# A change to a kernel

A Trainium2 kernel in Tile for eight cores. Each change is traced through the code before it is run; then its result is given, and at the end why.

## The inputs

From the reference program:

~~~python
D_MODEL = 1024
BATCH = 1
SEQ = 2048
DEPTH = 1
MIX_WIDTH = D_MODEL
ATT_WIDTH = MIX_WIDTH // 2
RWKV_WIDTH = MIX_WIDTH - ATT_WIDTH
HD_ATT = 64
H_ATT = ATT_WIDTH // HD_ATT
HD_RWKV = 64
H_RWKV = RWKV_WIDTH // HD_RWKV
Q_LORA = 256
KV_LATENT = 128
IDX_HEADS = 8
IDX_DIM = 64
TOPK_MAX = 256
Q_BLOCK = 128
NUM_BUCKETS = 32
MAX_DISTANCE = 128
DECAY_LORA = 64
AAA_LORA = 64
GATE_LORA = 160
GN_EPS = 64e-5
ATT_COLS = Q_LORA + KV_LATENT + IDX_DIM + IDX_HEADS
RWKV_COLS = 3 * RWKV_WIDTH + DECAY_LORA + AAA_LORA + GATE_LORA
IN_COLS = ATT_COLS + RWKV_COLS
D_FF = -(-8 * D_MODEL // 768) * 256
NORM_EPS = 1e-6
kernel_name = "hybrid_dsa_rwkv7_sandwich_adaln"
~~~

The reference program's inputs, by name, type and shape, before any split over the cores:

~~~text
x: bfloat16 [1, 2048, 1024]
c: bfloat16 [1, 1024]
rel_bias: bfloat16 [32, 8]
ada_w: bfloat16 [1, 1024, 6144]
ada_b: bfloat16 [1, 6144]
mix_pre_norm: bfloat16 [1, 1024]
mix_post_norm: bfloat16 [1, 1024]
ffn_pre_norm: bfloat16 [1, 1024]
ffn_post_norm: bfloat16 [1, 1024]
w_in: bfloat16 [1, 1024, 2280]
q_norm: bfloat16 [1, 256]
w_uq: bfloat16 [1, 256, 8, 64]
w_idx_q: bfloat16 [1, 256, 8, 64]
kv_norm: bfloat16 [1, 128]
idx_k_norm: bfloat16 [1, 64]
w_uk: bfloat16 [1, 8, 128, 64]
w_uv: bfloat16 [1, 8, 128, 64]
mu_shift: bfloat16 [1, 1824]
w0: bfloat16 [1, 512]
w_decay_up: bfloat16 [1, 64, 512]
a0: bfloat16 [1, 512]
w_aaa_up: bfloat16 [1, 64, 512]
w_gate_up: bfloat16 [1, 160, 512]
k_k: bfloat16 [1, 512]
k_a: bfloat16 [1, 512]
r_k: bfloat16 [1, 8, 64]
ln_x_gain: bfloat16 [1, 512]
ln_x_bias: bfloat16 [1, 512]
w_out: bfloat16 [1, 1024, 1024]
w_ffn_gate: bfloat16 [1, 1024, 2816]
w_ffn_up: bfloat16 [1, 1024, 2816]
w_ffn_down: bfloat16 [1, 2816, 1024]
~~~

## The kernel

This version passes the check below. Parts that the changes do not touch are left out, as marked.

~~~python
import contextlib
import ml_dtypes
import numpy as np
import concourse.bass as bass
import concourse.tile as tile
from concourse import mybir
from concourse.kernels.custom_comms.mesh import tile_mesh_allgather_device, tile_mesh_alltoall_device
F32 = mybir.dt.float32
BF = mybir.dt.bfloat16
FH = mybir.dt.float16
FR = mybir.dt.float32r
AF = mybir.ActivationFunctionType
OP = mybir.AluOpType
AX = mybir.AxisListType
GROUPS = [list(range(8))]
ALL8 = ("core_a", "core_b", "hbm")
NBIS = 13
DFF = 2816
NFT = DFF // 128
def input_shard_spec():
    return {"ada_w": (None, None, ALL8), "ada_b": (None, ALL8)}
def _t5_bucket(rel):
    nf = np.maximum(rel, 1).astype(np.float32)
    large = 16 + (np.log(nf / np.float32(16)) / np.float32(np.log(8.0)) * np.float32(16)).astype(np.int32)
    return np.where(rel < 16, rel, np.minimum(large, 31))
def _consts():
# ... lines 27 to 37 left out
    D = np.zeros((128, 8, 128))
# ... lines 39 to 42 left out
    E = np.zeros((128, 16))
    E[p, p % 16] = 1
    cols["E"] = E
    F = np.zeros((128, 8))
# ... lines 47 to 62 left out
class Arena:
    def __init__(self, pool, base, size):
        self.pool, self.cur, self.end, self.tags = pool, base, base + size, {}
    def __call__(self, shape, dt, name, tag=None, bufs=1, size=0):
        tag = tag or name
        if tag not in self.tags:
            n = mybir.dt.size(dt)
            for d in shape[1:]:
                n *= d
            n = max(size, (n + 31) // 32 * 32)
            self.tags[tag] = self.cur, bufs
            self.cur += n * bufs
            assert self.cur <= self.end, (name, self.cur, self.end)
        off, bufs = self.tags[tag]
        return self.pool.tile(shape, dt, name=name, tag=tag, bufs=bufs, offset=off)
def kernel(tc, ins, outs):
    with contextlib.ExitStack() as es:
        _kernel(tc, ins, outs, es)
def _kernel(tc, ins, outs, es):
    nc = tc.nc
    pid = nc.sync.partition_id()
    V, S, G, PE = nc.vector, nc.scalar, nc.gpsimd, nc.tensor
    dma = nc.sync.dma_start
    def mm(out, lhsT, rhs, start, stop):
        PE.matmul(out, lhsT, rhs, start=start, stop=stop, skip_group_check=True)
# ... lines 88 to 107 left out
    KB = 1024
    cp = Arena(big, 0 * KB, 44 * KB)
    attw = Arena(big, 44 * KB, 28 * KB)
    qsE = Arena(big, 72 * KB, 12 * KB)
    qs = Arena(big, 84 * KB, 56 * KB)
    qsB = Arena(big, 178 * KB, 28 * KB)
    rkA = Arena(big, 72 * KB, 8 * KB)
    rkB = Arena(big, 80 * KB, 28 * KB)
    rkP = Arena(big, 80 * KB, 8 * KB)
    rkC = Arena(big, 92 * KB, 16 * KB)
    scA = Arena(big, 108 * KB, 32 * KB)
    early = Arena(big, 140 * KB, 38 * KB)
    ew = Arena(big, 178 * KB, 12 * KB)
    ixS = Arena(big, 116 * KB, 8 * KB)
    ixr = Arena(big, 124 * KB, 4 * KB)
    ck = Arena(big, 194 * KB, 12 * KB)
    cr = Arena(big, 140 * KB, 28 * KB)
    cs = Arena(big, 168 * KB, 30 * KB)
    wk2 = Arena(big, 128 * KB, 12 * KB)
    fwA = Arena(big, 140 * KB, 25 * KB)
    fwX = Arena(big, 108 * KB, 16 * KB)
    fwW = Arena(big, 165 * KB, 40 * KB)
    fwD = Arena(big, 72 * KB, 55 * KB)
    fwO = Arena(big, 165 * KB, 32 * KB)
    PSB = {"ps": (0, 4), "wide": (0, 2), "acc": (8192, 1), "tp": (10240, 1), "r": (12288, 2), "acc2": (12288, 1), "tp2": (14336, 1)}
    def ps(tag="ps", dt=F32):
        off, bufs = PSB[tag]
        n = (512 if dt == F32 else 1024) * (2 if tag == "wide" else 1)
        return pp.tile([128, n], dt, name="ps_" + tag, tag=tag, bufs=bufs, offset=off)
    pos = {}
    def load_rows(part, dst, names, q):
        n = 0
        for name in names:
# ... lines 141 to 149 left out
            pos[name] = (part, n)
            n += full + (1 if rem else 0)
        return n
    crow = cp([14, 128], BF, "crow")
# ... lines 154 to 193 left out
    def K(name):
        a, n = coff[name]
        return kb[:, a:a + n]
# ... lines 197 to 207 left out
    def rsqrt(out, in_):
        n = 1
        for d in in_.shape[1:]:
            n *= d
        G.tensor_tensor(out, in_, nhalf[:in_.shape[0], :n], op=OP.pow)
    def C(name, i=0, n=1):
        part, o = pos[name]
        return cv[:, 128 * part + o + i:128 * part + o + i + n]
    def row_stat(src, npart, ncol, inv_n, eps, out, tag):
        junk = cp([128, 1024], BF, "junk", bufs=1)
        S.activation(junk[:npart, :ncol], src, AF.Square, accum_out=out)
        V.tensor_scalar(out, out, inv_n, eps, op0=OP.mult, op1=OP.add)
        rsqrt(out, out)
    def rst(tag="rs", bufs=4):
        return cp([128, 1], F32, tag, bufs=bufs)
    def norm_x(xt, tag):
        rs = rst(tag, 1)
        row_stat(xt, 128, 1024, 1.0 / 1024, 1e-6, rs[:], tag)
        xn = qsB([128, 1024], F32, "xn" + tag)
        V.tensor_scalar(xn[:], xt, rs[:], None, op0=OP.mult)
        return xn
# ... lines 229 to 276 left out
    def load_cv(part):
        pst2 = ps("tp", BF)
        PE.transpose(pst2[:, :128], vrow[part][:], identb)
        V.tensor_copy(cv[:, 128 * part:128 * part + 128], pst2[:, :128])
        if part == 0:
            V.tensor_copy(cvb[:], pst2[:, :16])
# ... lines 283 to 293 left out
    def norm_T(nm, hi, lo, coloff):
        for q in range(4):
# ... lines 296 to 299 left out
            for k in range(2):
                kt = 2 * q + k
                h32 = qs([128, 256], F32, "h32", bufs=NH32)
                if kt % 4 != 3:
                    S.activation(h32[:], p[:, 256 * k:256 * k + 256], AF.Identity, bias=modv[:, kt:kt + 1], scale=s_m[:, kt:kt + 1])
                else:
                    V.tensor_scalar(h32[:], p[:, 256 * k:256 * k + 256], s_m[:, kt:kt + 1], modv[:, kt:kt + 1], op0=OP.mult, op1=OP.add)
                hs = hi[:, kt, coloff:coloff + 256]
# ... lines 308 to 321 left out
    for kt in range(8):
        for t in range(2):
            for lo in (0, 1):
                l = hc_lo[:, kt, 128 * t:128 * t + 128] if lo else hc_hi[:, kt, 1 + 128 * t:129 + 128 * t]
                mm(pkv[t][:, 0:192], l, watt[:, kt, 264:456], lo == 0 and kt == 0, lo == 1 and kt == 7)
    kss = cp([128, 4], F32, "kss")
    for t in range(2):
        junk = cp([128, 1024], BF, "junk", bufs=1)
        S.activation(junk[:, 0:64], pkv[t][:, 128:192], AF.Square, scale=0.125, accum_out=kss[:, 2 * t:2 * t + 1])
        S.activation(junk[:, 0:128], pkv[t][:, 0:128], AF.Square, scale=128.0 ** -0.5, accum_out=kss[:, 2 * t + 1:2 * t + 2])
        V.tensor_scalar(kss[:, 2 * t:2 * t + 2], kss[:, 2 * t:2 * t + 2], 1e-6, None, op0=OP.add)
        rsqrt(kss[:, 2 * t:2 * t + 2], kss[:, 2 * t:2 * t + 2])
# ... lines 334 to 387 left out
    for t in range(2):
        p = ps()
        ps0.append(p)
        for kt in range(8):
            for lo in (0, 1):
                l = (hi_lo if lo else hi_hi)[:, kt, 128 * t:128 * t + 128]
                mm(p[:, 0:264], l, watt[:, kt, 0:264], lo == 0 and kt == 0, lo == 1 and kt == 7)
    rqs = cp([128, 2], F32, "rqs")
    for t in range(2):
        junk = cp([128, 1024], BF, "junk", bufs=1)
        S.activation(junk[:, 0:256], ps0[t][:, 8:264], AF.Square, scale=1.0 / 16, accum_out=rqs[:, t:t + 1])
    V.tensor_scalar(rqs[:], rqs[:], 1e-6, None, op0=OP.add)
    rsqrt(rqs[:], rqs[:])
# ... lines 401 to 405 left out
    for t in range(2):
# ... lines 407 to 415 left out
        sgs.append(sg)
        V.tensor_scalar(sg[:], ps0[t][:, 0:8], 0.0, 2.0, op0=OP.is_ge, op1=OP.mult)
        V.tensor_scalar(sg[:], sg[:], -1.0, None, op0=OP.add)
        V.tensor_tensor(aiw[:, t, :], ps0[t][:, 0:8], sg[:], op=OP.mult)
# ... lines 420 to 463 left out
    def proj(i, m):
        p = ps("r")
        for kt in range(8):
            mm(p[:m, 0:257], wrk[:, kt, 128 * i:128 * i + m], hc_hi[:, kt, :], kt == 0, kt == 7)
        return p
# ... lines 469 to 471 left out
    def shifted(i, m, out):
        p = proj(i, m)
        s1 = ew([128, 257], F32, "s1", bufs=1)
        S.activation(s1[:m], p[:m, 0:257], AF.Copy, scale=C("mu_shift", i)[:m])
        V.scalar_tensor_tensor(out, p[:m, 1:257], omu[:m, i:i + 1], s1[:m, 0:256], op0=OP.mult, op1=OP.add)
# ... lines 477 to 491 left out
    GC = cp([128, 4, 4], F32, "GC")
# ... lines 493 to 498 left out
    CD = -0.5 * float(np.exp(-0.5))
# ... lines 500 to 504 left out
    L = rkB(A4, F32, "L")
# ... lines 506 to 521 left out
    ninv = cp([128, 16], F32, "ninv")
    V.tensor_scalar(ninv[:], pnt[:, 0:16], 1e-24, None, op0=OP.max)
    rsqrt(ninv[:], ninv[:])
    nex = ew([128, 16, 64], FH, "nex", tag="kk2")
# ... lines 526 to 536 left out
    V.tensor_scalar(f2(ld), f2(ld), CD, CD, op0=OP.mult, op1=OP.add)
# ... lines 538 to 543 left out
    V.tensor_tensor(f2(k2), f2(k_), f2(t1), op=OP.mult)
# ... lines 545 to 547 left out
    for a in range(4):
        shifted(8 + a, 128, Vt[:, a, :])
    for half in range(2):
        pkn = ps("r")
        for a in (2 * half, 2 * half + 1):
            for t in range(2):
                o = 256 * (a - 2 * half) + 128 * t
                mm(pkn[:, o:o + 128], nex[:, 8 * t + 2 * a:8 * t + 2 * a + 2, :].rearrange("p a n -> p (a n)"), ident16[:], True, True)
        h2 = lambda T: T[:, 2 * half:2 * half + 2, :].rearrange("p a t -> p (a t)")
        V.tensor_tensor(h2(kk), h2(kk), pkn[:], op=OP.mult)
    V.tensor_tensor(f2(bb), f2(kk), f2(tha), op=OP.mult)
    V.tensor_tensor(f2(At), f2(kk), f2(Gp), op=OP.mult)
    V.tensor_tensor(f2(Btl), f2(bb), f2(Gi), op=OP.mult)
    V.tensor_tensor(f2(Kt), f2(k2), f2(Gi), op=OP.mult)
    V.tensor_tensor(f2(Rt), f2(r_), f2(Gf), op=OP.mult)
# ... lines 563 to 572 left out
        V.tensor_tensor(bv[:, a, :], pbn[:, 0:256], Vt[:, a, :], op=OP.mult)
        pg = ps("r")
        mm(pg[:, 0:256], wgu[:, 0, 128 * a:128 * a + 128], gd[:, 0, :], True, False)
        mm(pg[:, 0:256], wgu[0:32, 1, 128 * a:128 * a + 128], gd[0:32, 1, :], False, True)
        S.copy(gT[:, a, :], pg[:, 0:256])
    tok = {"V": tokV}
    for nm, src in (("A", At), ("V", Vt), ("B", Bh), ("K", Kh)):
        dst = tokV if nm == "V" else cr([128, 2, 4, 128], BF, "tok" + nm)
        p = ps("r", BF)
        for cpi in range(2):
            for a in range(4):
                o = 128 * (4 * cpi + a)
                PE.transpose(p[:, o:o + 128], src[:, a, 128 * cpi:128 * cpi + 128], identb)
        S.copy(dst[:].rearrange("p c a n -> p (c a n)"), p[:])
        tok[nm] = dst
    PQ = rkP([64, 4, 8, 128], BF, "PQ")
    DG = cr([128, 2, 8, 64], BF, "DG")
    pgc = ps("r")
    GC64 = cp([128, 2, 4, 4], F32, "GC64")
    for e in range(2):
        for par in range(2):
            mm(pgc[64 * e:64 * e + 64, 16 * par:16 * par + 16], ident32[:, 64 * par:64 * par + 64], GC[:].rearrange("p a c -> p (a c)"), True, True)
    V.tensor_copy(GC64[:].rearrange("p e a c -> p (e a c)"), pgc[:, 0:32])
    for c in range(4):
        rows = slice(64 * (c % 2), 64 * (c % 2) + 64)
        G.tensor_tensor(DG[rows, c // 2].rearrange("p (a e) n -> p e a n", e=2), ident32[rows, rows].unsqueeze(1).unsqueeze(1).to_broadcast([64, 2, 4, 64]),
                        GC64[rows, :, :, c].unsqueeze(3).to_broadcast([64, 2, 4, 64]), op=OP.mult)
    def v4(p):
        return p[:].rearrange("p (a n) -> p a n", a=4)
    P4 = [128, 4, 128]
    grp = {}
    def chunk_group(cpi, par):
        sl = lambda T, a: T[64 * par:64 * par + 64, a, 128 * cpi:128 * cpi + 128]
        tk = lambda nm, a: tok[nm][:, cpi, a, 64 * par:64 * par + 64]
        def four(f):
            p = ps("r")
            for a in range(4):
                f(p[:, 128 * a:128 * a + 128], a)
            return p
        def masked(lh, rh, mask, dst):
            p = four(lambda o, a: mm(o, sl(lh, a), sl(rh, a), True, True))
            V.tensor_tensor(dst[:], v4(p), K(mask).unsqueeze(1).to_broadcast(P4), op=OP.mult)
            return dst
        gi = 2 * cpi + par
        NT = masked(Btl, At, "mup", cr(P4, BF, "NT0", bufs=2))
        N = cr(P4, BF, "N0", bufs=2)
        p = ps("r", BF)
        for a in range(4):
            PE.transpose(p[:, 128 * a:128 * a + 128], NT[:, a, :], identb)
        S.copy(N[:].rearrange("p a n -> p (a n)"), p[:, 0:512])
        AkT = masked(Kt, At, "mup", cr(P4, BF, "AkT", bufs=2))
        X = cr(P4, BF, "X", bufs=4)
        p = ps("r")
        for a in range(4):
            mm(p[:, 64 * a:64 * a + 64], AkT[:, a, :], tk("V", a), True, True)
        S.copy(X[:, :, 64:128], p[:, 0:256].rearrange("p (a n) -> p a n", a=4))
        G.tensor_copy(X[:, :, 0:64], tok["A"][:, cpi, :, 64 * par:64 * par + 64])
        yield
        for k in range(6):
            p = ps("r")
            mm(p[:], identb, X[:].rearrange("p a n -> p (a n)"), True, False)
            for a in range(4):
                mm(p[:, 128 * a:128 * a + 128], NT[:, a, :], X[:, a, :], False, True)
            Xn = rkC(P4, BF, f"XF{gi}", tag=f"XF{gi}") if k == 5 else cr(P4, BF, "X", bufs=4)
            (V.tensor_copy if k % 2 else S.copy)(Xn[:], v4(p))
            X = Xn
            if k < 5:
                pt = four(lambda o, a: mm(o, N[:, a, :], NT[:, a, :], True, True))
                NTn = cr(P4, BF, "NTk", bufs=4)
                S.copy(NTn[:], v4(pt))
                if k < 4:
                    pn = four(lambda o, a: mm(o, NT[:, a, :], N[:, a, :], True, True))
                    Nn = cr(P4, BF, "Nk", bufs=4)
                    S.copy(Nn[:], v4(pn))
                    N = Nn
                NT = NTn
            yield
        RbT = masked(Btl, Rt, "mupi", rkC(P4, BF, f"RbT{gi}"))
        RkT = masked(Kt, Rt, "mupi", rkC(P4, BF, f"RkT{gi}"))
        yield
        for e in range(2):
            c = 2 * cpi + e
            rows = slice(64 * e, 64 * e + 64)
            p = ps("r")
            hsel = lambda T: T[:, c].rearrange("p (a e) n -> p e a n", e=2)[:, par]
            pv = p[0:64].rearrange("p (a n) -> p a n", a=4)
            dg = DG[rows, cpi].rearrange("p (a e) n -> p e a n", e=2)[:, par]
            mm(pv[:, :, 0:64], identb[rows, rows], dg, True, False)
            for a in range(4):
                mm(p[0:64, 128 * a:128 * a + 64], X[rows, a, 0:64], tk("B", a)[rows], False, True)
                mm(p[0:64, 128 * a + 64:128 * a + 128], tk("K", a)[rows], tk("V", a)[rows], False, False)
                mm(p[0:64, 128 * a + 64:128 * a + 128], tk("B", a)[rows], X[rows, a, 64:128], False, True)
            S.copy(hsel(PQ), pv)
        FT = rkC([64, 4, 128], BF, f"FT{gi}")
        p = ps("r")
        for a in range(4):
            mm(p[0:64, 128 * a:128 * a + 128], X[:, a, 0:64], RbT[:, a, :], True, False)
            mm(p[0:64, 128 * a:128 * a + 128], K("sel")[:, 64 * par:64 * par + 64], Rt[:, a, 128 * cpi:128 * cpi + 128], False, True)
        S.copy(FT[:], p[0:64].rearrange("p (a n) -> p a n", a=4))
        grp[cpi, par] = (X, RbT, RkT, FT)
    for cpi in range(2):
        gens = [chunk_group(cpi, par) for par in range(2)]
        while gens:
            for g in list(gens):
                if next(g, 1):
                    gens.remove(g)
    Sj = ixS([128, 2, 8, 128], FR, "Sj")
    for t in range(2):
        sE = cp([128, 8, 16], BF, "sE", bufs=2)
        G.tensor_tensor(sE[:], K("E").unsqueeze(1).to_broadcast([128, 8, 16]), sgs[t][:].unsqueeze(2).to_broadcast([128, 8, 16]), op=OP.mult)
        p4 = ps("tp")
        mm(p4[:, 0:8], sE[:].rearrange("p h i -> p (h i)"), K("F"), True, True)
        sgc = cp([128, 8], F32, "sgc", bufs=2)
        V.tensor_copy(sgc[:], p4[:, 0:8])
        V.tensor_tensor(Sj[:, t], K("D").rearrange("p (j q) -> p j q", j=8), sgc[:].unsqueeze(2).to_broadcast([128, 8, 128]), op=OP.mult)
    scA.tags.update(pen=(108 * KB, 1), sc2=(116 * KB, 1), cjunk=(124 * KB, 1), score0=(128 * KB, 1), score1=(132 * KB, 1))
    pen = scA([128, 2, 1024], F32, "pen")
    itmp = scA([128, 1024], F32, "itmp", tag="score0")
    G.iota(itmp[:], pattern=[[1, 1024]], base=0, channel_multiplier=0, allow_small_or_imprecise_dtypes=True)
    itm2 = scA([128, 1024], F32, "itm2", tag="score1", size=8 * KB)
    G.iota(itm2[:], pattern=[[1, 1024]], base=0, channel_multiplier=-8, allow_small_or_imprecise_dtypes=True)
    V.tensor_scalar(pen[:, 0, :], itmp[:], -1e-30, None, op0=OP.mult)
    V.tensor_scalar(itmp[:], itmp[:], 1024.0, -1e-30, op0=OP.add, op1=OP.mult)
    V.tensor_scalar(itm2[:], itm2[:], rt[:, 0:1], -1e30, op0=OP.is_gt, op1=OP.mult)
    V.tensor_tensor(pen[:, 1, :], itmp[:], itm2[:], op=OP.add)
    def keyaps(base, k0, n):
        r = []
        k = k0
        while k < k0 + n:
            if k % 256 == 0 and k0 + n - k >= 256:
                m = (k0 + n - k) // 256
                r.append((k - k0, 256 * m, kvg[:, k // 256:k // 256 + m, base:base + 256]))
                k += 256 * m
            else:
                r.append((k - k0, 128, kvg[:, k // 256, base + k % 256:base + k % 256 + 128]))
                k += 128
        return r
    score = [scA([128, 1024 * (t + 1)], F32, f"score{t}") for t in range(2)]
    maskn = [attw([128, 1024 * (t + 1)], BF, f"maskn{t}") for t in range(2)]
    Bs = cp([128, 2], F32, "Bs")
    def idx_scores(t):
        bnd = cp([128, 4], F32, f"bnd{t}")
        nch = 2 * (t + 1)
        for c in range(nch):
            scps = ps("acc" if c % 2 == 0 else "tp")
            js = [j for j in range(7, -1, -1) if 128 * (8 * t + j + 1) > 512 * c]
            for j in js:
                n = min(512, 128 * (8 * t + j + 1) - 512 * c)
                p = ps()
                for o, w, ap in keyaps(512, 512 * c, n):
                    mm(p[:, o:o + w], iqT[:, t, j, :], ap, o == 0, False)
                for o, w, ap in keyaps(512, 512 * c, n):
                    mm(p[:, o:o + w], iqlo[:, t, j, :], ap[0:64], False, True)
                rhi = ixr([128, 512], FR, "rhi", bufs=2)
                S.activation(rhi[:, :n], p[:, :n], AF.Relu)
                mm(scps[:, :n], Sj[:, t, j, :], rhi[:, :n], j == js[0], j == js[-1])
            V.tensor_reduce(bnd[:, c:c + 1], scps[:], axis=AX.X, op=OP.max, apply_absolute_value=True)
            diag = c >= 2 * t
            pc = pen[:, 1 if diag else 0, 512 * (c % 2):512 * (c % 2) + 512]
            V.tensor_tensor(score[t][:, 512 * c:512 * c + 512], scps[:], pc, op=OP.add)
        B = Bs[:, t:t + 1]
        V.tensor_reduce(B, bnd[:, 0:nch], axis=AX.X, op=OP.max)
        V.tensor_scalar(B, B, 1.01, 1e-20, op0=OP.mult, op1=OP.add)
    idx_scores(0)
    bj0 = Arena(big, 204 * KB, 2 * KB)
    bs0 = Arena(big, 190 * KB, 4 * KB)
    def bisect(t):
        ZE, ZS = 1e-26, 2.0 ** -88
        nk = 1024 * (t + 1)
        na = 1024 * t
        nd = nk - na
        n1 = lambda nm: cp([128, 1], F32, f"{nm}{t}")
        tt_, cnt, sgn, u0, u1, z, sc, w, kth = [n1(nm) for nm in ("tt_", "cnt", "sgn", "u0", "u1", "z", "sc", "w", "kth")]
        B = Bs[:, t:t + 1]
        stp = cp([128, 32], F32, f"stp{t}")
        def junk():
            return scA([128, 2048], BF, "cjunk1", tag="cjunk") if t else bj0([128, 1024], BF, "cjunk0")
        def count():
            jk = junk()
            if t:
                jka = scA([128, 2048], BF, "cjunk2", tag="sc2")
                S.activation(jka[:, :na], score[t][:, nd:], AF.Sign, bias=tt_[:], scale=-1.0, accum_out=sgn[:])
            V.tensor_scalar(jk[:, :nd], score[t][:, :nd], tt_[:], 0.0, op0=OP.is_ge, op1=OP.add, accum_out=cnt[:])
            if t:
                V.scalar_tensor_tensor(cnt[:], cnt[:], 2.0, sgn[:], op0=OP.mult, op1=OP.subtract)
        lim = 512.0 - na if t else 256.0
        V.memset(tt_[:], ZE)
        count()
        V.tensor_scalar(u0[:], cnt[:], lim, None, op0=OP.is_ge)
        V.tensor_scalar(tt_[:], B, 0.5, ZE, op0=OP.mult, op1=OP.add)
        V.tensor_scalar(tt_[:], tt_[:], u0[:], -ZE, op0=OP.mult, op1=OP.add)
        count()
        V.tensor_scalar(u1[:], cnt[:], lim, None, op0=OP.is_ge)
        V.tensor_tensor(z[:], u1[:], u0[:], op=OP.is_gt)
        V.tensor_scalar(sc[:], z[:], -1.0, 1.0, op0=OP.mult, op1=OP.add)
        V.tensor_scalar(sc[:], sc[:], B, None, op0=OP.mult)
        V.scalar_tensor_tensor(sc[:], z[:], ZS, sc[:], op0=OP.mult, op1=OP.add)
        V.tensor_scalar(w[:], u1[:], 0.5, 0.75, op0=OP.mult, op1=OP.add)
        V.tensor_scalar(w[:], w[:], u0[:], -0.5, op0=OP.mult, op1=OP.add)
        V.tensor_tensor(tt_[:], w[:], sc[:], op=OP.mult)
        V.tensor_scalar(stp[:], kf[:, 16:48], sc[:], None, op0=OP.mult)
        for it in range(2, NBIS):
            count()
            V.tensor_scalar(cnt[:], cnt[:], lim, -0.5, op0=OP.is_ge, op1=OP.add)
            V.scalar_tensor_tensor(tt_[:], cnt[:], stp[:, it - 1:it], tt_[:], op0=OP.mult, op1=OP.add)
        V.tensor_tensor(tt_[:], tt_[:], stp[:, NBIS - 1:NBIS], op=OP.add)
        jk = junk()
        V.tensor_scalar(jk[:, :nk], score[t][:], tt_[:], 0.0, op0=OP.is_ge, op1=OP.add, accum_out=cnt[:])
        sc2 = scA([128, 2048], F32, "sc2_1", tag="sc2") if t else bs0([128, 1024], F32, "sc2_0")
        V.scalar_tensor_tensor(sc2[:, :nk], jk[:, :nk], -1e32, score[t][:], op0=OP.mult, op1=OP.add)
        v8 = cp([128, 8], F32, f"v8_{t}")
        V.max(v8[:], sc2[:, :nk])
        V.tensor_scalar(cnt[:], cnt[:], -1.0, 255.0, op0=OP.mult, op1=OP.add)
        V.tensor_scalar(cnt[:], cnt[:], 0.0, 7.0, op0=OP.max, op1=OP.min)
        oh8 = cp([128, 8], F32, f"oh8_{t}")
        V.scalar_tensor_tensor(oh8[:], kf[:, 0:8], cnt[:], v8[:], op0=OP.is_equal, op1=OP.mult)
        V.tensor_reduce(kth[:], oh8[:], axis=AX.X, op=OP.add)
        if t == 0:
            V.memset(kth[0:32, :], -1e29)
        V.tensor_scalar(maskn[t][:], score[t][:], kth[:], -1e30, op0=OP.is_lt, op1=OP.mult)
    bisect(0)
    idx_scores(1)
    bisect(1)
    XB = cs([64, 8, 128], BF, "XB", bufs=2)
    G.memset(XB[:, :, 64:128], 0.0)
    G.tensor_copy(XB[:, :, 0:64], ident32[0:64, 0:64].unsqueeze(1).to_broadcast([64, 8, 64]))
    for c in range(4):
        XBn = cs([64, 8, 128], BF, "XB", bufs=2)
        for hf in range(2):
            p = ps("r")
            pv = p[0:64].rearrange("p (a n) -> p a n", a=4)
            mm(pv[:, :, 64:128], identb[0:64, 0:64], PQ[:, c, 4 * hf:4 * hf + 4, 64:128], True, False)
            for h in range(4 * hf, 4 * hf + 4):
                mm(p[0:64, 128 * (h - 4 * hf):128 * (h - 4 * hf) + 128], PQ[:, c, h, 0:64], XB[:, h, :], False, True)
            (V.tensor_copy if hf else S.copy)(XBn[:, 4 * hf:4 * hf + 4, :], pv)
        XB = XBn
    st_my = cs([64, 2, 8, 64], BF, "st_my")
    p = ps("r", BF)
    for h in range(8):
        PE.transpose(p[0:64, 64 * h:64 * h + 64], XB[:, h, 0:64], identb[0:64, 0:64])
    S.copy(st_my[:, 0].rearrange("p h n -> p (h n)"), p[0:64, 0:512])
    G.tensor_copy(st_my[:, 1], XB[:, :, 64:128])
    stg = cs([64, 8, 1024], BF, "stg")
    tile_mesh_allgather_device(tc, stg[:], st_my[:].rearrange("p a h n -> p (a h n)"), "R p f -> S p R f", replica_groups=GROUPS)
    Sall = cs([64, 8, 512], BF, "Sall")
    G.memset(Sall[:, 0, :], 0.0)
    G.tensor_copy(Sall[:, 1, :], stg[:, 0, 512:1024])
    for R in range(1, 7):
        p = ps("r")
        mm(p[0:64, :], identb[0:64, 0:64], stg[:, R, 512:1024], True, False)
        for h in range(8):
            mm(p[0:64, 64 * h:64 * h + 64], stg[:, R, 64 * h:64 * h + 64], Sall[:, R, 64 * h:64 * h + 64], False, True)
        S.copy(Sall[:, R + 1, :], p[0:64, :])
    Sc = rkB([64, 4, 512], BF, "Sc", tag="lp")
    V.tensor_copy(Sc[:, 0, :], Sall[:, bass.ds(V.partition_id(), 1), :].rearrange("p o n -> p (o n)"))
    for c in range(3):
        p = ps("r")
        mm(p[0:64, :], identb[0:64, 0:64], PQ[:, c, :, 64:128], True, False)
        for h in range(8):
            mm(p[0:64, 64 * h:64 * h + 64], PQ[:, c, h, 0:64], Sc[:, c, 64 * h:64 * h + 64], False, True)
        S.copy(Sc[:, c + 1, :], p[0:64, :])
    yr_my = cp([128, 8, 4, 32], BF, "yr_my")
    for cpi in range(2):
        p = ps("r")
        for h in range(8):
            a, par = h // 2, h % 2
            X, RbT, RkT, FT = grp[cpi, par]
            mm(p[:, 64 * h:64 * h + 64], RkT[:, a, :], tokV[:, cpi, a, 64 * par:64 * par + 64], True, False)
            mm(p[:, 64 * h:64 * h + 64], RbT[:, a, :], X[:, a, 64:128], False, False)
            for e in range(2):
                mm(p[64 * e:64 * e + 64, 64 * h:64 * h + 64], FT[:, a, 64 * e:64 * e + 64], Sc[:, 2 * cpi + e, 64 * h:64 * h + 64], False, e == 1)
        p8 = p[:].rearrange("p (h i) -> p h i", h=8)
        mean = cp([128, 8], F32, "gmean", bufs=2)
        V.tensor_reduce(mean[:], p8, axis=AX.X, op=OP.add, negate=True)
        V.tensor_scalar(mean[:], mean[:], 1.0 / 64, None, op0=OP.mult)
        yc = cs([128, 8, 64], F32, "yc", tag="stg")
        V.tensor_tensor(yc[:], p8, mean[:].unsqueeze(2).to_broadcast([128, 8, 64]), op=OP.add)
        sq = cs([128, 8, 64], F32, "sq", tag="Sall")
        S.activation(sq[:], yc[:], AF.Square)
        va = cp([128, 8], F32, "gva", bufs=2)
        V.tensor_reduce(va[:], sq[:], axis=AX.X, op=OP.add)
        V.tensor_scalar(va[:], va[:], 1.0 / 64, 64e-5, op0=OP.mult, op1=OP.add)
        rsqrt(va[:], va[:])
        yn = cs([128, 8, 64], FH, "yn", tag="XB")
        V.tensor_tensor(yn[:], yc[:], va[:].unsqueeze(2).to_broadcast([128, 8, 64]), op=OP.mult)
        pt = ps("r", FH)
        for a in range(4):
            PE.transpose(pt[:, 128 * a:128 * a + 128], yn[:, 2 * a:2 * a + 2, :].rearrange("p h i -> p (h i)"), ident16[:])
        y = cs([128, 4, 128], FH, "y", tag="st_my")
        for a in range(4):
            S.activation(y[:, a, :], pt[:, 128 * a:128 * a + 128], AF.Identity, bias=C("ln_x_bias", a), scale=C("ln_x_gain", a))
        V.tensor_tensor(y[:], y[:], bv[:, :, 128 * cpi:128 * cpi + 128], op=OP.add)
        V.tensor_tensor(yr_my[:, :, :, 16 * cpi:16 * cpi + 16].rearrange("p s a m -> p a m s"), y[:].rearrange("p a (m s) -> p a m s", s=8), gT[:, :, 128 * cpi:128 * cpi + 128].rearrange("p a (m s) -> p a m s", s=8), op=OP.mult)
    yrT = cp([128, 8, 4, 32], BF, "yrT")
    tile_mesh_alltoall_device(tc, yrT[:].rearrange("p s a m -> p s (a m)"), yr_my[:].rearrange("p s a m -> p s (a m)"), replica_groups=GROUPS)
    yrc = attw([128, 4, 256], BF, "yrc")
    G.tensor_copy(yrc[:].rearrange("p a (s m) -> p a s m", s=8), yrT[:].rearrange("p s a m -> p a s m"))
    oT = attw([128, 8, 256], FH, "oT")
    yT = attw([128, 4, 256], BF, "yT")
    def attention(t, j):
        nb = 8 * t + j + 1
        n = 128 * nb
        nu = t + 1
        nms = cp([128, 2], F32, "nms", bufs=3)
        sms = cp([128, 2], F32, "sms", bufs=3)
        sfx = "2" if t == 1 and j % 2 else ""
        ops = ps("acc" + sfx)
        for un in range(nu):
            k0 = 1024 * un
            nk = min(1024, n - k0)
            p = ps("wide")
            for c0 in range(0, nk, 512):
                w = min(512, nk - c0)
                for o, ww, ap in keyaps(0, k0 + c0, w):
                    mm(p[:, c0 + o:c0 + o + ww], qaT[:, t, j, :], ap, o == 0, False)
                b0 = max(n - 256, k0 + c0, 0)
                b1 = k0 + c0 + w
                if b1 > b0:
                    mm(p[:, b0 - k0:b1 - k0], ident16[:], Bt[:, b0 - (n - 256):b1 - (n - 256)], False, False)
                mm(p[:, c0:c0 + w], K("R")[:, 128 * j:128 * j + 128], maskn[t][:, k0 + c0:k0 + c0 + w], False, True)
            V.tensor_reduce(nms[:, un:un + 1], p[:, 0:nk], axis=AX.X, op=OP.max, negate=True)
            pr = wk2([128, 1024], FH, "pr", bufs=3)
            S.activation(pr[:, 0:nk], p[:, 0:nk], AF.Exp, bias=nms[:, un:un + 1], accum_out=sms[:, un:un + 1])
            pt = ps("tp" + sfx, FH)
            for b in range(nk // 128):
                PE.transpose(pt[:, 128 * b:128 * b + 128], pr[:, 128 * b:128 * b + 128], ident16[:])
            pT = wk2([128, 1024], FH, "pT", bufs=3)
            if (2 * j + un) % 3:
                V.tensor_copy(pT[:, 0:nk], pt[:, 0:nk])
            else:
                S.copy(pT[:, 0:nk], pt[:, 0:nk])
            for b in range(nk // 128):
                kb_ = k0 // 128 + b
                mm(ops[:, 128 * un:128 * un + 128], pT[:, 128 * b:128 * b + 128], kvg[:, kb_ // 2, 256 + 128 * (kb_ % 2):384 + 128 * (kb_ % 2)], un == 0 and b == 0, b == nk // 128 - 1)
        osb = cp([128, 128], FH, "osb", bufs=2)
        wn = cp([128, 2], F32, "wn", bufs=3)
        if nu == 1:
            V.reciprocal(wn[:, 0:1], sms[:, 0:1])
            V.tensor_scalar(osb[:], ops[:, 0:128], wn[:, 0:1], None, op0=OP.mult)
        else:
            nm = cp([128, 1], F32, "nm", bufs=3)
            V.tensor_reduce(nm[:], nms[:], axis=AX.X, op=OP.min)
            S.activation(wn[:], nms[:], AF.Exp, bias=nm[:], scale=-1.0)
            V.tensor_tensor(sms[:], sms[:], wn[:], op=OP.mult)
            V.tensor_reduce(nm[:], sms[:], axis=AX.X, op=OP.add)
            V.reciprocal(nm[:], nm[:])
            V.tensor_scalar(wn[:], wn[:], nm[:], None, op0=OP.mult)
            o0 = cp([128, 128], F32, "o0", bufs=2)
            S.activation(o0[:], ops[:, 0:128], AF.Copy, scale=wn[:, 0:1])
            V.scalar_tensor_tensor(osb[:], ops[:, 128:256], wn[:, 1:2], o0[:], op0=OP.mult, op1=OP.add)
        pt = ps("tp" + sfx, FH)
        PE.transpose(pt[:, 0:128], osb[:], ident16[:])
        S.activation(oT[:, :, 128 * t + 16 * j:128 * t + 16 * j + 16], pt[:, 0:128].rearrange("p (h i) -> p h i", h=8), AF.Copy, scale=C("kv_norm"))
    def out_heads(t):
        for a in range(4):
            p = ps()
            for e in range(2):
                mm(p[64 * e:64 * e + 64, 0:128], wuv[:, 2 * a + e, :], oT[:, 2 * a + e, 128 * t:128 * t + 128], True, True)
            S.copy(yT[:, a, 128 * t:128 * t + 128], p[:, 0:128])
    for j in range(8):
        attention(0, j)
    out_heads(0)
    s_f = cp([128, 8], F32, "s_f")
    V.scalar_tensor_tensor(s_f[:], modv[:, 32:40], 1.0, C("ffn_pre_norm", 0, 8), op0=OP.add, op1=OP.mult)
    g_m = cp([128, 8], F32, "g_m")
    V.tensor_tensor(g_m[:], modv[:, 16:24], C("mix_post_norm", 0, 8), op=OP.mult)
    g_f = cp([128, 8], F32, "g_f")
    V.tensor_tensor(g_f[:], modv[:, 40:48], C("ffn_post_norm", 0, 8), op=OP.mult)
    def bcast_rows(col, nm):
        o = fwA([128, 1024], BF, nm)
        for q in range(2):
            p = ps("r")
            for k in range(4):
                dg = cp([128, 128], FH, "dg", bufs=2)
                V.tensor_scalar(dg[:], identb, col[:, 4 * q + k:4 * q + k + 1], None, op0=OP.mult)
                mm(p[:, 128 * k:128 * k + 128], K("ones"), dg[:], True, True)
            S.copy(o[:, 512 * q:512 * q + 512], p[:])
        return o
    gmv = bcast_rows(g_m, "gmv")
    gfv = bcast_rows(g_f, "gfv")
    x1 = fwA([128, 2, 1024], F32, "x1")
    hfT = fwA([128, 8, 256], FH, "hfT")
    wo = ins["w_out"][0].rearrange("(k p) c -> p k c", p=128)
    wots = []
    for k in range(0, 8, 2):
        wot = fwX([128, 2, 1024], BF, "wot", bufs=4)
        dma(out=wot[:], in_=wo[:, k:k + 2, :])
        wots.append(wot)
    def post(pq, resid, gv, out):
        ss = cp([128, 2], F32, "ss2", bufs=2)
        junk = cp([128, 1024], BF, "junk", bufs=1)
        for q in range(2):
            S.activation(junk[:, 0:512], pq[q][:], AF.Square, accum_out=ss[:, q:q + 1])
        V.tensor_tensor(ss[:, 0:1], ss[:, 0:1], ss[:, 1:2], op=OP.add)
        V.tensor_scalar(ss[:, 0:1], ss[:, 0:1], 1.0 / 1024, 1e-6, op0=OP.mult, op1=OP.add)
        r = rst("rsp", 2)
        rsqrt(r[:], ss[:, 0:1])
        for q in range(2):
            tmp = fwA([128, 512], F32, "tmp", bufs=2)
            V.scalar_tensor_tensor(tmp[:], pq[q][:], r[:], gv[:, 512 * q:512 * q + 512], op0=OP.mult, op1=OP.mult)
            V.tensor_tensor(out[:, 512 * q:512 * q + 512], tmp[:], resid[:, 512 * q:512 * q + 512], op=OP.add)
    def mix_out(t):
        pmx = [ps("ps"), ps("ps")]
        for k in range(8):
            l = yT[:, k, 128 * t:128 * t + 128] if k < 4 else yrc[:, k - 4, 128 * t:128 * t + 128]
            for q in range(2):
                mm(pmx[q][:], l, wots[k // 2][:, k % 2, 512 * q:512 * q + 512], k == 0, k == 7)
        post(pmx, xi[:, t, :], gmv, x1[:, t, :])
        rs = rst("rsx", 2)
        row_stat(x1[:, t, :], 128, 1024, 1.0 / 1024, 1e-6, rs[:], "rsx")
        xn = fwA([128, 1024], FH, "x1n")
        V.tensor_scalar(xn[:], x1[:, t, :], rs[:], None, op0=OP.mult)
        p = ps("r", FH)
        for k in range(8):
            PE.transpose(p[:, 128 * k:128 * k + 128], xn[:, 128 * k:128 * k + 128], ident16[:])
        for k in range(8):
            if k % 2:
                V.tensor_scalar(hfT[:, k, 128 * t:128 * t + 128], p[:, 128 * k:128 * k + 128], s_f[:, k:k + 1], modv[:, 24 + k:25 + k], op0=OP.mult, op1=OP.add)
            else:
                S.activation(hfT[:, k, 128 * t:128 * t + 128], p[:, 128 * k:128 * k + 128], AF.Identity, scale=s_f[:, k:k + 1], bias=modv[:, 24 + k:25 + k])
    attention(1, 0)
# ... lines 994 to 1003 left out
    def after_yr(T):
        G.tensor_copy(T, yrT[0:1, 7, 0, 0:8])
# ... lines 1006 to 1018 left out
    def gate_up(f, c0, nc_):
        wg2, wu2, wd2 = wts[f // 2]
        e = f % 2
        p = ps()
        for kt in range(8):
            mm(p[:, 0:nc_], wg2[:, kt, 128 * e:128 * e + 128], hfT[:, kt, c0:c0 + nc_], kt == 0, kt == 7)
        for kt in range(8):
            mm(p[:, 256:256 + nc_], wu2[:, kt, 128 * e:128 * e + 128], hfT[:, kt, c0:c0 + nc_], False, kt == 7)
        sl_ = fwA([128, 256], F32, "sl_", bufs=3)
        S.activation(sl_[:, :nc_], p[:, 0:nc_], AF.Tanh, scale=0.5)
        V.scalar_tensor_tensor(sl_[:, :nc_], sl_[:, :nc_], 1.0, p[:, 0:nc_], op0=OP.add, op1=OP.mult)
        V.scalar_tensor_tensor(actT[:, f, c0:c0 + nc_], sl_[:, :nc_], 0.5, p[:, 256:256 + nc_], op0=OP.mult, op1=OP.mult)
    def down(f, t, pf):
        for q in range(2):
            mm(pf[q][:], actT[:, f, 128 * t:128 * t + 128], wts[f // 2][2][:, f % 2, 512 * q:512 * q + 512], f == 0, f == NFT - 1)
# ... lines 1034 to 1064 left out
~~~

## The check

Each version is built for the chip and then run in the instruction-level simulator with its race detector on. The run must end, and the outputs must be finite and agree with the reference within bounds. A version can fail by a data race, a semaphore race, a deadlock, NaN or inf, wrong values, a read of memory that it has not written, or a refusal by the build. The simulator fills memory that was never written with NaN and refuses most reads of bytes that still belong to an earlier tile. Tile gives a tile its slot at its first write; tiles of one tag take their slots in the order in which the code first writes them, while other ready work may be reordered; a deadlock over slots is found when the kernel is built. The race detector takes semaphore waits and drains, with what follows from them, as order. Queue order serves between TensorE's matmuls and transposes, except in the row-tile case below; on another engine it does not order a compute instruction's write after an earlier compute instruction's read, whatever the distance. It also counts as data races, when nothing orders them, two engines on one PSUM bank and 32-partition quadrant, reads included; two matmuls from different row tiles of one tiling mode into one bank and quadrant; and two Pool instructions in which different Q7 cores both read or both write the same 16 partitions, the cores being counted from each operand's start partition. A wait on an engine's compute instruction covers its earlier compute instructions. Most reads of SBUF or PSUM bytes last written under another tensor's name are refused, padding included.

## Change 1, to the kernel above

~~~diff
--- before.py
+++ after.py
@@ -770,15 +770,29 @@
         V.tensor_scalar(w[:], u1[:], 0.5, 0.75, op0=OP.mult, op1=OP.add)
         V.tensor_scalar(w[:], w[:], u0[:], -0.5, op0=OP.mult, op1=OP.add)
         V.tensor_tensor(tt_[:], w[:], sc[:], op=OP.mult)
+        scl, inv, half = n1("scl"), n1("inv"), n1("half")
+        V.tensor_scalar(inv[:], z[:], -1.0, 1.0, op0=OP.mult, op1=OP.add)
+        V.tensor_scalar(inv[:], inv[:], B, None, op0=OP.mult)
+        V.scalar_tensor_tensor(inv[:], z[:], 1e-30, inv[:], op0=OP.mult, op1=OP.add)
+        V.reciprocal(scl[:], inv[:])
+        V.tensor_tensor(tt_[:], tt_[:], scl[:], op=OP.mult)
+        V.tensor_tensor(sc[:], sc[:], scl[:], op=OP.mult)
+        a16 = scA([128, 2048], FH, "a16_1", tag="sc2") if t else bs0([128, 1024], FH, "a16_0", tag="sc2_0", size=4 * KB)
+        V.tensor_scalar(a16[:, :nk], score[t][:], scl[:], 60000.0, op0=OP.mult, op1=OP.min)
         V.tensor_scalar(stp[:], kf[:, 16:48], sc[:], None, op0=OP.mult)
         for it in range(2, NBIS):
-            count()
-            V.tensor_scalar(cnt[:], cnt[:], lim, -0.5, op0=OP.is_ge, op1=OP.add)
+            jk = scA([128, 2048], FH, "cjunk1h", tag="cjunk") if t else bj0([128, 1024], FH, "cjunk0h", tag="cjunk0")
+            V.tensor_scalar(jk[:, :nk], a16[:, :nk], tt_[:], 0.0, op0=OP.is_ge, op1=OP.add, accum_out=cnt[:])
+            V.tensor_scalar(cnt[:], cnt[:], 256.0, -0.5, op0=OP.is_ge, op1=OP.add)
             V.scalar_tensor_tensor(tt_[:], cnt[:], stp[:, it - 1:it], tt_[:], op0=OP.mult, op1=OP.add)
         V.tensor_tensor(tt_[:], tt_[:], stp[:, NBIS - 1:NBIS], op=OP.add)
+        V.scalar_tensor_tensor(half[:], tt_[:], -1.0, tt_[:], op0=OP.mult, op1=OP.max)
+        V.tensor_scalar(half[:], half[:], 2.0 ** -10, 2.0 ** -23, op0=OP.mult, op1=OP.add)
+        V.tensor_tensor(tt_[:], tt_[:], half[:], op=OP.add)
+        V.tensor_tensor(tt_[:], tt_[:], inv[:], op=OP.mult)
         jk = junk()
         V.tensor_scalar(jk[:, :nk], score[t][:], tt_[:], 0.0, op0=OP.is_ge, op1=OP.add, accum_out=cnt[:])
-        sc2 = scA([128, 2048], F32, "sc2_1", tag="sc2") if t else bs0([128, 1024], F32, "sc2_0")
+        sc2 = scA([128, 2048], F32, "sc2_1", tag="sc2") if t else bs0([128, 1024], F32, "sc2_0", tag="sc2_0")
         V.scalar_tensor_tensor(sc2[:, :nk], jk[:, :nk], -1e32, score[t][:], op0=OP.mult, op1=OP.add)
         v8 = cp([128, 8], F32, f"v8_{t}")
         V.max(v8[:], sc2[:, :nk])
~~~

### Trace

1. The hunks, in order.
 - Three `[128, 1]` F32 tiles `scl`, `inv`, `half` per `t`, from arena `cp`. `inv` is B or 1e-30 by `z`, and `scl` is its reciprocal. `tt_` and `sc` are multiplied by `scl`.
 - A new fp16 copy `a16` of `score[t]`: tag `sc2` in `scA` for t=1, tag `sc2_0` in `bs0` for t=0.
 - The loop over `it` loses `count()`, and so its ScalarE half for t=1. It compares all `nk` columns of `a16`, writes an FH `jk` under tags `cjunk`/`cjunk0`, and uses limit 256.
 - After the loop, `half` widens the threshold and `inv` scales it back.
 - `sc2_0` now carries an explicit tag.
 - No PSUM bank and no hand-written semaphore is touched.

2. Space. `n1` costs 32 bytes a tile after rounding, so 3 tiles for 2 values of t add 192 bytes to `cp`. Its 44 KB total cannot be formed, since many allocations are left out. `bs0` is 4 KB: `a16_0` is 1024 x 2 = 2048 bytes, but `size=4 * KB` makes the recorded slot 4096, ending at 194 KB. `sc2_0` is 1024 x 4 = 4096 bytes at the same offset. `cjunk0h` is 2048 bytes in the 2 KB of `bj0`. For t=1, `a16_1` is 4096 bytes inside 116..124 KB, and `cjunk1h` is 4096 bytes at 124..128 KB, with `score0` above it. All fit.

3. Could the slots deadlock? For t=1 the first two `count()` calls write `cjunk2` under tag `sc2`; its only access is that ScalarE write. `a16_1` is first written next. The loop reads `a16_1` in trips it=2, 7 and 12 alike, and never asks for another `sc2` tile, because `count()` is gone from the loop. `sc2_1` is first written after the twelfth trip's read. For t=0 the order is `a16_0`, loop, `sc2_0`. The junk tiles go `cjunk0`, `cjunk0`, eleven times `cjunk0h`, then `cjunk0`, each finished before the next. No tile waits for a later one.

4. Could a reused slot race? `cjunk2` is written by ScalarE while `a16_1` is written by VectorE in the same bytes. The ScalarE instruction also produces `sgn`, which `V.scalar_tensor_tensor(cnt[:], cnt[:], 2.0, sgn[:], ...)` reads, and the slot release depends on the accessors of `cjunk2`. On VectorE, `sc2_1` follows reads of `a16_1`, again through a tile release. Tile generates those waits. The removed `count()` carried only its own ScalarE/VectorE dependency, and its inputs `score[t]` and `tt_` keep theirs.

5. Who writes each new read? `inv` is written from `z` before `reciprocal` reads it. `scl` precedes its uses on `tt_`, `sc` and `a16`. `a16[:, :nk]` is written for 1024 or 2048 columns, exactly what the loop reads. `half` is written before its in-place update. The final exact count writes all `nk` columns of a BF `jk` before `sc2` is formed. The widths agree.

6. Operand legality. All new instructions are VectorE on SBUF from partition 0. Pointer scalars are F32 beside an fp16 stream, and the Trainium skill's Vector page says a scalar is converted at its own dtype. The accumulator `cnt` is F32. Two-input operations start in the same quadrant. Nothing here is refused.

7. Is limit 256 the same test for t=1? The old form was 2*cnt - sgn >= 512 - 1024, where sgn = 1024 - 2*cnt_rest apart from ties. That reduces to cnt + cnt_rest >= 256. The new full count matches.

8. Scaled thresholds with z=0. `sc` becomes about 1 and `tt_` becomes `w`: 0.25, 0.75 or -0.5. Real scores lie in about [-1, 1] after division by B. fp16 rounding is at most 2^-11 relative, and `half` adds 2^-10 of |tt| plus 2^-23, so the upper edge remains above the 256th score. The remaining window is the last step plus a few parts in 2^11. With 2048 scores, a couple of entries are expected in it, within the eight that `V.max` returns. This is an estimate, but not a likely source of wrong values.

9. Scaled thresholds with z=1. ZS = 2^-88 = 3.23e-27, so `sc` = 3231 and `tt_` = -1616 after the factor 1e30. Zero scores carry -1e-30 times an index up to 2047, and fp16 holds those integers exactly. The last steps are about one index, so the window again has few entries. Positive scores can exceed fp16 range, and `min 60000` bounds them.

10. What bounds the other side? The passing code sets masked keys by `V.tensor_scalar(itm2[:], itm2[:], rt[:, 0:1], -1e30, op0=OP.is_gt, op1=OP.mult)`, adds that to `pen[:, 1, :]`, and adds `pen` to `score`. For t=0 both 512-column chunks are diagonal (`c >= 2 * t`), so score[0] holds -1e30 wherever the causal test succeeds. For t=1 the same holds for columns 1024..2047.

11. Follow one such entry. With z=0 and B=1, `scl` is 1. The product is -1e30, `min(-1e30, 60000)` leaves -1e30, and the output is FH. The finite fp16 limit is 65504, so IEEE conversion gives -inf. For B=100 the product is -1e28, also -inf. With z=1 the product is -1e60, already -inf in fp32. No ordinary B saves it: B would have to exceed 1e25.

12. Does -inf spoil the arithmetic? The loop performs only `is_ge` on it, giving 0, which is the right count, and `sc2` and `maskn` are formed from finite `score[t]`. So the output need not change. The infinity is nevertheless stored in `a16` and then read eleven times. The passing bisection stays finite here: its penalties are -1e30 and -1e32 in F32, and `maskn` holds -1e30 in BF, whose range covers it. Whether the simulator stops at a stored infinity, or fp16 conversion saturates, is not stated by the Trainium skill. That decides between a stop on the way and a pass.

13. Weighing. Slots, order, legality and selection arithmetic close. The one certain abnormal event is the negative overflow in the write of `a16`, met first at t=0 in code order, with an upper clamp and no lower one. If intermediate values must be finite, it stops there; otherwise the comparison absorbs it. The forecast leans to the infinity being caught, with a substantial chance of passing.

Verdict before the run: it produces NaN or inf (chance of passing: 40 in 100).

### Result

The version produced NaN or inf.

~~~text
concourse.bass_interp.WorkerFailure: Worker process crashed during simulation: 1 (exit code 1), 2 (exit code 1), 4 (exit code 1), 5 (exit code 1), 7 (exit code 1), 8 (exit code 1)
Worker 1 raised bass_rust.NonfiniteError: a16_0_2064 has 66520 nonfinite elements, 50.750732421875%
(The other workers' errors are in this exception's `raised`, and on stderr.)
~~~

## Trying a fix

Step 11 found this overflow. Worker 1's 66520 nonfinite values are 50.75 per cent of the 128 x 1024 elements of `a16_0`. Masked keys likely give at most 65920; ordinary negatives in z=1 rows, scaled by 1e30, likely give the rest. Both bounds must precede scaling.

~~~diff
--- before.py
+++ after.py
@@ -779,5 +779,10 @@
         V.tensor_tensor(sc[:], sc[:], scl[:], op=OP.mult)
         a16 = scA([128, 2048], FH, "a16_1", tag="sc2") if t else bs0([128, 1024], FH, "a16_0", tag="sc2_0", size=4 * KB)
-        V.tensor_scalar(a16[:, :nk], score[t][:], scl[:], 60000.0, op0=OP.mult, op1=OP.min)
+        V.tensor_scalar(half[:], inv[:], -60000.0, None, op0=OP.mult)
+        V.tensor_scalar(u0[:], inv[:], 60000.0, None, op0=OP.mult)
+        for c in range(0, nk, 512):
+            cl = scA([128, 512], F32, "cjunk1f", tag="cjunk") if t else bj0([128, 512], F32, "cjunk0f", tag="cjunk0")
+            V.tensor_scalar(cl[:], score[t][:, c:c + 512], half[:], u0[:], op0=OP.max, op1=OP.min)
+            V.tensor_scalar(a16[:, c:c + 512], cl[:], scl[:], None, op0=OP.mult)
         V.tensor_scalar(stp[:], kf[:, 16:48], sc[:], None, op0=OP.mult)
         for it in range(2, NBIS):
~~~

Each score is clamped in F32 to plus or minus 60000 times `inv`, so scaling yields about 60000 at most in magnitude, even for z=1. Thresholds stay below 3300, so counts are unchanged. `half` and `u0` are free there, so `cp` does not grow; each 2048-byte chunk fits the junk slots and is consumed before the next. The remaining risk is a selection window holding more than eight scores after fp16 rounding, or a hidden refusal. Chance of passing: 80 in 100.

The patched version passed the check.

The pass confirms that bounding both signs removes the nonfinite values; it was not run on a chip. The patch cures the fault and keeps the fp16 search, at the price of one more VectorE pass over the scores than change 1 made, with both passes now in 512-column chunks. "Both bounds must precede scaling" is too strong: they need only precede the FH write, and the lower one also any F32 write of the scaled scores, since with z=1 the product -1e60 is -inf in F32 too. The 65920 is a guess at how the left-out lines fill `rt`.

## Why change 1 failed

The rule comes from the check and the message: outputs must be finite, and the run stops when a VectorE instruction reads nonfinite values from a float tile, even where that instruction is only a comparison. fp16 is finite only up to 65504, in both signs. Before the change the penalties stayed in F32 and BF, whose range covers -1e30, so these lines needed no lower bound.

On a chip only the checker objects, since `is_ge` turns -inf into 0, the right count, and `sc2` and `maskn` are computed from finite `score[t]` (not run).

The trace in hindsight. The forecast was right, by the right cause. Steps 10 and 11 decided it.

Step 3 is false in "after the twelfth trip's read": `range(2, NBIS)` with NBIS = 13 has 11 trips, so the trip with `it` = 12 is the eleventh and last, as the "eleven times" in step 3 itself says. The order of the slots that step 3 gives is unaffected.

Step 12's open doubt is settled for the simulator: its fp16 write gives nonfinite values and it stops on them. Whether the chip saturates is not shown.

Steps 8 and 9 rested on the unseen contents of `kf` for the step sizes, and on an estimate of the window. The patched version keeps that search and passed, so neither led to wrong values on the inputs of the check.

To carry over. When scores carrying a -1e30 mask are scaled into an fp16 tile, check both signs against 65504 after the scale, and if the scores themselves are then clamped, check every sentinel later compared with them.
